# A change to a kernel

A Trainium2 kernel in raw Bass. Each change is traced through the code before it is run; then its result is given, and at the end why.

## The inputs

From the reference program:

~~~python
D_MODEL = 1024
BATCH = 1
SEQ = 512
DEPTH = 2
HEAD_DIM = 64
H_A = D_MODEL // HEAD_DIM
KV_A = 4
G_A = H_A // KV_A
WINDOW_A = 128
BLOCK_A = 128
H_B = D_MODEL // HEAD_DIM
DILATED_GROUPS = ((128, 1), (512, 4), (2048, 16))
N_GROUPS_B = len(DILATED_GROUPS)
BLOCK_B = 64
D_FF = -(-8 * D_MODEL // (3 * 256)) * 256
RMS_EPS = 1e-6
NEG = -1e30
DEPTH_2 = 1
CTX_LEN = 256
GRID_W = 64
H_M = 8
D_HM = 64
W_M = H_M * D_HM
H_R = 8
D_HR = 64
W_R = H_R * D_HR
MIX_W = W_M + W_R
W_LORA = 64
A_LORA = 64
G_LORA = 128
CONV_K = 3
CONV_CH = 2 * W_M + 3 * W_R
SECTION_WIDTHS = (W_M, W_M, W_R, W_R, W_R, W_M, W_M, 4 * H_M, W_LORA, W_LORA, A_LORA, G_LORA)
IN_COLS = sum(SECTION_WIDTHS)
SPLIT_POINTS = tuple(int(v) for v in np.cumsum(SECTION_WIDTHS)[:-1])
CHUNK = 64
N_GROUPS = 4
E_PER_GROUP = 8
N_EXPERTS = N_GROUPS * E_PER_GROUP
TOP_K_IN_GROUP = 2
D_EXPERT = 512
MOE_BLOCK = 256
ALPHA = (2.0 * DEPTH_2) ** 0.25
BETA = (8.0 * DEPTH_2) ** -0.25
DECAY_SCALE = math.exp(-0.5)
def setup_inputs(seed=0):
    out = dict(first_inputs(seed))
    for name, value in second_inputs(seed + 1).items():
        if name != "x":
            out[name + "_2"] = value
    return out
def setup_inputs(seed=0):
    import zlib
    import numpy as np
    out = dict(_drawn_inputs(seed))
    spreads = {}
    factors = {'norm_mix': 3.337,
     'sink_a': 21.344,
     'ctx_2': 3.955,
     'c_ctx_2': 3.542,
     'm_bias_i_2': 14.157,
     'm_bias_f_2': 2.698,
     'm_norm_w_2': 4.641,
     'r_kk_2': 138.409,
     'r_ka_2': 3.158,
     'r_norm_w_2': 4.119,
     'r_norm_b_2': 19.394,
     'ln2_b_2': 2.823,
     'rt_g_b_2': 19.681,
     'rt_e_b_2': 14.563}
    for name, (base, spread) in spreads.items():
        noise = np.random.default_rng([zlib.crc32(name.encode()), seed]).standard_normal(out[name].shape)
        drawn = base * np.exp(spread * noise) if base else spread * noise
        out[name] = jnp.asarray(drawn.astype(out[name].dtype))
    for name, factor in factors.items():
        out[name] = (out[name] * factor).astype(out[name].dtype)
    return out
~~~

## The kernel

This version passes the check below. Parts that the changes do not touch are left out, as marked.

~~~python
import itertools
from contextlib import ExitStack, contextmanager, nullcontext
import numpy as np
import concourse.bass as bass
from concourse import mybir
F32 = mybir.dt.float32
F32R = mybir.dt.float32r
U32 = mybir.dt.uint32
FLAG = mybir.dt.bfloat16
ALU = mybir.AluOpType
ACT = mybir.ActivationFunctionType
AX = mybir.AxisListType
P = 128
D = 1024
DC = D // P
# ... lines 16 to 18 left out
HEADS = 16
D_FF = -(-8 * D // (3 * 256)) * 256
FC = D_FF // P
BLOCKS = 16
UNIT = BLOCKS * P
RING = 4
# ... lines 25 to 30 left out
U_V_B = 3 * DC * DC // BLOCKS
U_QK_B = 3
WARM_UP = 24
class Weights:
    def __init__(self, ring, stream, loaded, used, hi_ready, lo_ready, units):
        self.ring, self.stream, self.loaded, self.used, self.units = ring, stream, loaded, used, units
# ... lines 37 to 42 left out
    def write_hi(self, act, j, i):
        n = self.at + i
        act.wait_ge(self.loaded[n % RING], 16 * (j + (n // RING + 1)))
# ... lines 46 to 48 left out
    def write_hi_by(self, dve, i):
        n = self.at + i
        dve.wait_ge(self.loaded[n % RING], 16 * (n // RING + 1))
# ... lines 52 to 70 left out
    def load(self, sp, n):
        sp.dma_start(self.ring[n % RING][:, :], self.stream[n]).then_inc(self.loaded[n % RING], 16)
    def refill(self, sp, i):
        n = self.at + i
        sp.wait_ge(self.used, n + 1)
        sp.dma_start(self.ring[n % RING][:, :], self.stream[n + RING]).then_inc(self.loaded[n % RING], 16)
    def feed(self, sp, units, ahead=RING, first=0, rounds=0, between=None):
        def one(j, i):
            n = self.at + i
            sp.wait_ge(self.used, j * RING + (n + 1))
            sp.dma_start(self.ring[n % RING][:, :], self.stream[j * RING + (n + RING)]).then_inc(
                self.loaded[n % RING], 16)
        last = max(0, min(units - RING + ahead, self.units - RING - self.at))
        whole = last // RING
        if between is not None:
            for i in range(rounds * RING):
                one(0, i)
            between()
        if whole > 1:
            with sp.Fori(rounds, whole) as j:
                for i in range(RING):
                    one(j, i)
        else:
            whole = 0
        for i in range(max(first, whole * RING), last):
            one(0, i)
def over(eng, count, step, body, least=2):
# ... lines 98 to 108 left out
class Core:
    def __init__(self, nc):
        self.nc, self.retired, self.open, self.kept = nc, [], None, {}
    def semaphores(self, name, names):
        if self.open is not None:
            return self.kept[name]
        fresh = [self.nc.alloc_semaphore(f"{name}_{n}") for n in names]
        if self.retired:
            self.nc.clear_and_free_semaphores(self.retired)
        self.retired = fresh
        return fresh
    @contextmanager
    def joined(self, stages):
        self.kept = {name: [self.nc.alloc_semaphore(f"{name}_{n}") for n in names] for name, names in stages}
# ... lines 123 to 131 left out
class Normed:
    NAMES = ("h_hi_ready", "h_lo_ready", "summed", "mean_ready", "root_ready", "rstd_ready", "turned", "columns_ready")
    def __init__(self, ctx, nc, c, x, h, gain, name, columns=0, fresh=False):
        self.name = name
        self.c, self.x, self.h, self.gain, self.columns, self.fresh = c, x, h, gain, columns, fresh
        self.squares = ctx.enter_context(nc.sbuf_tensor(f"{name}_squares", [P, 2, T], F32)) if fresh else None
        self.before = None
    def names(self):
        return self.NAMES + (Squares.NAMES if self.fresh else ())
    def use(self, semaphores):
        n = len(self.NAMES)
        (self.h_hi_ready, self.h_lo_ready, self.summed, self.mean_ready, self.root_ready, self.rstd_ready, self.turned,
         self.columns_ready) = semaphores[:n]
        if self.fresh:
            self.sq = Squares(self.c, self.x, self.squares, semaphores[n:n + 2])
        return semaphores[len(self.names()):]
    def gain_of(self, k):
        return self.c.cols[:, self.gain + k:self.gain + k + 1]
    def early(self, name, squares):
        self.use(self.c.semaphores(name, self.NAMES))
        self.before = squares
# ... lines 153 to 188 left out
    def mean(self, dve):
        dve.wait_ge(self.summed, 1)
        dve.tensor_scalar(self.c.rstd[:, :], self.c.bank[5], 1.0 / D, EPS, ALU.mult, ALU.add).then_inc(self.mean_ready, 1)
    def tensor(self, pe):
# ... lines 193 to 196 left out
        pe.matmul(self.c.bank[5], self.c.ones[:, :], self.c.squares[:, :], start=True, stop=True).then_inc(self.summed, 1)
# ... lines 198 to 204 left out
class Squares:
    NAMES = ("squared", "added_up")
    def __init__(self, c, x, tmp, semaphores):
        self.c, self.x, self.tmp = c, x, tmp
        self.squared, self.added = semaphores
# ... lines 210 to 223 left out
def ffn_stage(nc, c, w, h, x, name, normed, next_gain=None, ahead=1, rows=(), then=None, stored=None):
    with ExitStack() as ctx:
        def sb(n, shape, dt=F32):
            return ctx.enter_context(nc.sbuf_tensor(f"{name}_{n}", shape, dt))
        hidden = sb("hidden_hi", [P, FC, T], F32R), sb("hidden_lo", [P, FC, T], F32R)
        silu, whole = sb("silu", [P, 2, T]), sb("whole", [P, 2, T])
        squares_of = sb("squares", [P, 2, T])
        zsum = sb("zsum", [P, T]) if next_gain is not None else None
        (squares, added_up, gated, up_ready, z_added, sums_done, gate_done, silu_ready, whole_ready, hidden_hi_ready, hidden_ready, down_done,
         added) = c.semaphores(name, FFN_NAMES)
# ... lines 234 to 238 left out
        with c.block() as block:
# ... lines 240 to 254 left out
            def _(pe):
# ... lines 256 to 289 left out
                if next_gain is not None:
# ... lines 291 to 293 left out
                    pe.matmul(bank[6], c.ones[:, :], c.squares[:, :], start=True, stop=True).then_inc(sums_done, 1)
# ... lines 295 to 358 left out
class ContextNorm:
    NAMES = ("ctx_loaded", "ctx_step", "ctx_var_ready", "ctx_root_ready", "ctx_rstd_ready", "ctx_normed", "ctx_turned", "ctx_placed", "ctx_hi_ready",
             "ctx_lo_ready", "ctx_stored")
    def __init__(self, c, of, room, small, scale, shift, kept):
        self.c, self.of, self.scale, self.shift, self.kept = c, of, scale, shift, kept
        self.rows, self.src, *self.parts = room
        self.parts_of, self.stats, self.rstd = small
    def use(self, semaphores):
        (self.loaded, self.step, self.var_ready, self.root_ready, self.rstd_ready, self.normed, self.turned, self.placed, self.hi_ready,
         self.lo_ready, self.stored) = semaphores
    def load(self, sp):
        for j in range(CTX // P):
            sp.dma_start(self.rows[:, j, :], self.of[:, j, :]).then_inc(self.loaded, 16)
    def store(self, sp):
        sp.wait_ge(self.hi_ready, DC)
        sp.dma_start(self.kept[0], self.parts[0][:, :, :].bitcast(F32)).then_inc(self.stored, 16)
        sp.wait_ge(self.lo_ready, DC)
        sp.dma_start(self.kept[1], self.parts[1][:, :, :].bitcast(F32)).then_inc(self.stored, 16)
    def moments(self, dve):
        dve.wait_ge(self.loaded, 16 * (CTX // P))
# ... lines 379 to 419 left out
def out_stage(nc, c, w, o, parts, x, name, then, kept=None, context=None):
    BANKS = 7 if context else 8
    with ExitStack() as ctx:
        chunk_done, added, o_hi_ready, o_ready, x_back, squared, added_up, parts_read, *more = c.semaphores(name, None)
# ... lines 424 to 430 left out
        with c.block() as block:
            @block.sync
            def _(sp):
                if context:
                    context.load(sp)
                if kept is not None:
                    sp.wait_ge(o_ready, DC)
                    sp.dma_start(x[:, :, :], kept).then_inc(x_back, 16)
# ... lines 439 to 522 left out
def project_a_stage(nc, c, w, h, x, x_of, ident, gain, q, k_, v, scale, constants):
    KVC = 2
    bank = c.bank
    with ExitStack() as ctx:
        normed = Normed(ctx, nc, c, x, h, gain, "proj_a", columns=1, fresh=True)
        fresh = c.semaphores("proj_a", normed.names() + ("chunk_done", "copied", "v_done", "v_copied", "scale_loaded",
                                                        "constants_loaded"))
        chunk_done, copied, v_done, v_copied, scale_loaded, constants_loaded = normed.use(fresh)
        with nc.Block() as block:
            @block.sync
            def _(sp):
# ... lines 534 to 543 left out
                sp.wait_ge(constants_loaded, 16 * len(constants))
# ... lines 545 to 589 left out
            def _(dve):
# ... lines 591 to 604 left out
                        dve.tensor_tensor(k_[:, m_ - DC, :], bank[m_ % 4][:, :], c.rstd[:, :], ALU.mult).then_inc(copied, 1)
                for t in range(TT):
                    if t < TT - 1:
                        dve.wait_ge(v_done, t + 1)
                    else:
                        dve.wait_ge(w.used, w.at + U_QKV_A)
# ... lines 611 to 626 stand in the diff
        act.wait_ge(self.cond_loaded, 16)
        act.activation(room, room, ACT.Silu).then_inc(self.cond_ready, 1)
# ... lines 629 to 658 stand in the diff
        dve.wait_ge(self.summed, len(self.steps))
        dve.wait_ge(self.bias_loaded, 16)
        mod, mod1, both = self.mod, self.mod1, self.both
        step = chain_of(dve, self.step)
        step(dve.tensor_tensor(mod[:, :, 0], mod[:, :, 0], mod[:, :, 1], ALU.add), False)
        step(dve.tensor_tensor(mod1[:, 0:both, 0], mod1[:, 0:both, 0], mod1[:, 0:both, 1], ALU.add))
        step(dve.tensor_tensor(mod[:, :, 0], mod[:, :, 0], self.bias[:, :], ALU.add), False)
        step(dve.tensor_tensor(mod[:, 0:both, 1], mod1[:, 0:both, 0], self.bias[:, 0:both], ALU.add))
        step(dve.tensor_scalar(mod1[:, :, 0], mod[:, :, 0], 1.0, None, ALU.add), False)
        step(dve.tensor_scalar(mod1[:, 0:both, 1], mod[:, 0:both, 1], 1.0, None, ALU.add))
class PairItem:
    def __init__(self, heads, slopes, dist, scores, values, out):
        self.heads, self.slopes, self.dist, self.scores, self.values, self.out = heads, slopes, dist, scores, values, out
        self.keys = dist.shape[-1]
ATTENTION_NAMES = ("scores_done", "biased", "negtop_ready", "sink_shifted", "prob_ready", "sunk_ready", "total_ready", "rden_ready", "prob_scaled",
                   "turned", "probT_ready", "out_done", "out_copied", "pair_chunk_done", "pair_chunk_copied")
def attention_stage(nc, c, w, items, name, sink, project=None, modulation=None, copied=()):
    N = len(items)
    WIDE = max(i.keys for i in items)
    DEEP = 2 if WIDE <= T else 1
# ... lines 679 to 681 left out
    with ExitStack() as ctx:
        def sb(n, shape):
            return ctx.enter_context(nc.sbuf_tensor(f"{name}_{n}", shape, F32))
        prob = sb("prob", [P, SB, 2, WIDE])
        probT = sb("probT", [P, 2, WIDE])
        top, negtop, den, sunk, total, rden = (sb(n, [P, N, 2]) for n in ("top", "negtop", "den", "sunk", "total", "rden"))
        (scores_done, biased, negtop_ready, sink_shifted, prob_ready, sunk_ready, total_ready, rden_ready, prob_scaled,
         turned, probT_ready, out_done, out_copied, pair_chunk_done, pair_chunk_copied) = c.semaphores(name, ATTENTION_NAMES)
        if modulation:
            modulation.place(ctx, nc)
        O = c.bank[6]
        per = project.chunks if project else 0
        pairs = project.pairs if project else 0
        in_pair = N // pairs if pairs else N + 1
        def S(i, half):
            return c.bank[2 * half + i % 2] if DEEP == 2 else c.wide[half]
# ... lines 698 to 719 left out
        with c.block() as block:
# ... lines 721 to 730 left out
            def _(pe):
# ... lines 732 to 772 left out
                for i in range(N + LAG + 1):
                    chunks = chunks_after(i)
                    if i < N:
                        it = items[i]
                        if i >= DEEP:
                            pe.wait_ge(biased, 2 * (i - DEEP) + 2)
# ... lines 779 to 784 left out
                    for chunk in chunks[:-1]:
                        pair_chunk(*chunk)
                    if LAG + 1 <= i:
                        values(i - LAG - 1)
                    for chunk in chunks[-1:]:
                        pair_chunk(*chunk, range(DC // 2))
                    if LAG <= i < N + LAG:
                        transposes(i - LAG, 0)
                    for chunk in chunks[-1:]:
                        pair_chunk(*chunk, range(DC // 2, DC))
# ... lines 795 to 797 left out
            def _(dve):
# ... lines 799 to 805 left out
                    dve.reciprocal(rden[:, i, :], src[:, i, :]).then_inc(rden_ready, 1)
                    dve.wait_ge(rden_ready, i + 1)
                    keys = items[i].keys
                    for half in HALVES:
                        dve.tensor_scalar(prob[:, i % SB, half, 0:keys], prob[:, i % SB, half, 0:keys], rden[:, i, half:half + 1], None,
                                          ALU.mult).then_inc(prob_scaled, 1)
# ... lines 812 to 818 stand in the diff
                for j in range(per):
                    project.copy(dve, w, 0, j, pair_chunk_done, pair_chunk_copied)
                    if j >= 1:
                        sums(2)
                for i in range(N + LAG + 1):
                    if i < N:
# ... lines 825 to 828 left out
                        for half in HALVES:
                            dve.tensor_tensor_reduce(prob[:, i % SB, half, 0:it.keys], S(i, half)[:, 0:it.keys], it.dist, -it.slopes[half],
                                                     -3e38, ALU.add, ALU.max, top[:, i, half:half + 1]).then_inc(biased, 1)
                        dve.wait_ge(biased, 2 * i + 2)
                        dve.tensor_scalar(negtop[:, i, :], top[:, i, :], -1.0, None, ALU.mult).then_inc(negtop_ready, 1)
                        if sink is not None:
                            at = it.heads[0]
# ... lines 836 to 860 stand in the diff
                        modulation.finish(dve)
                    if i == N:
                        w.write_hi_by(dve, project.units if project else 0)
                    if i == N + 1:
                        if project:
                            dve.wait_ge(w.lo_ready, w.split_at(w.at + project.units))
                        w.write_lo(dve, 0, project.units if project else 0)
            @block.scalar
            def _(act):
# ... lines 870 to 873 left out
                def write_hi(n):
                    w.write_hi(act, 0, n)
                    if n >= 2:
                        w.refill(act, n - 2)
                for j in range(0, per, 2):
                    write_hi(j // 2 + 1)
                for i in range(N + LAG):
# ... lines 881 to 889 left out
                    due = [unit_of(*chunk) for chunk in chunks_after(i)]
# ... lines 891 to 908 left out
def attention_a_items(q, k_, v, dist, o):
    items = []
    for m in range(DC):
        heads = [m // 4 * 8 + m % 4 + 4 * half for half in range(2)]
        kvs = [m // 4 * 2 + half for half in range(2)]
        rows = [slice(half * DH, (half + 1) * DH) for half in range(2)]
        for b in range(TT):
            first, last = max(0, b - 1), min(TT, b + 2)
# ... lines 917 to 927 left out
def attention_b_items(qk, v, dist, o):
    items = []
    for m in range(DC):
        heads = [2 * m, 2 * m + 1]
        rows = [slice(half * DH, (half + 1) * DH) for half in range(2)]
        cols = [slice(h * DH, (h + 1) * DH) for h in heads]
        buf = qk[m % 2]
        for r in range(TT):
# ... lines 936 to 943 left out
            items.append(PairItem(heads, [slopes()[h] for h in heads], dist[:, r, :], scores, values,
                                  o[:, m, :].rearrange("p (i r) -> p r i", r=4)[:, r, :]))
    return items
class ProjectB:
    chunks, pairs, units = 6, DC, U_QK_B * DC
    def __init__(self, c, h, qk, scale):
        self.c, self.h, self.qk, self.scale = c, h, qk, scale
# ... lines 951 to 954 left out
    def copy(self, eng, w, pair, j, done, copied):
        n = pair * self.chunks + j
# ... lines 957 to 960 left out
        src, dst, rstd = self.bank_of(pair, j), self.qk[pair % 2][:, j, :], self.c.rstd[:, :]
        if j != 1:
            src, rstd = (v.rearrange("p (i r) -> p r i", r=4) for v in (src, rstd))
            dst = dst.rearrange("p (r i) -> p r i", r=4)
        if j % 2 == 0:
            eng.scalar_tensor_tensor(out=dst, in0=src, scalar=self.scale[:, pair:pair + 1], in1=rstd, op0=ALU.mult, op1=ALU.mult).then_inc(copied, 1)
# ... lines 967 to 973 stand in the diff
        copied_act, copied_dve, dist_loaded, dist_ready, constants_loaded = c.semaphores("v_b", V_B_NAMES)
        def columns(n, t):
            return c.rstd_columns[:, min(n // 2, 1), t:t + 1]
        with c.block() as block:
            @block.sync
            def _(sp):
                sp.wait_ge(x_added, DC)
                sp.dma_start(whole_dist[:, :, :], dist[1]).then_inc(dist_loaded, 16)
# ... lines 982 to 989 stand in the diff
                for n in range(w.split, U_V_B + 1):
                    w.write_lo(pool, 0, n)
            @block.tensor
            def _(pe):
                for n in range(6):
# ... lines 995 to 1016 left out
            def _(act):
                w.write_hi(act, 0, 1)
                normed.root(act)
                modulation.silu(act, cond)
                for n in range(6):
# ... lines 1022 to 1030 left out
                    if n == 2:
                        act.wait_ge(dist_loaded, 16)
                        act.copy(dist[0], whole_dist[:, :, :]).then_inc(dist_ready, 1)
            @block.vector
            def _(dve):
                normed.vector(dve)
                for n in range(6):
                    dve.wait_ge(w.used, w.at + 2 * n + 2)
# ... lines 1039 to 1044 stand in the diff
MC = DM // P
NH = 8
CTX = 256
TA = CTX + T
TAT = TA // P
GRID_W = 64
# ... lines 1051 to 1059 left out
E_GROUPS, E_EACH = 4, 8
# ... lines 1061 to 1065 left out
class Entry:
    NAMES = ("zeroed", "mean_ready", "floor_ready", "power_ready", "power_root_ready", "x_scale_ready", "centered", "squared", "square_summed", "power_turned",
             "var_ready", "var_root_ready", "scale_ready", "scaled", "placed", "h_hi_ready", "h_lo_ready", "x_ready", "loaded", "stored")
    def __init__(self, c, x, kept, h, room, gain, scale, shift, pads, loads):
        self.c, self.x, self.kept, self.h, self.scale, self.shift, self.pads, self.loads = c, x, kept, h, scale, shift, pads, loads
        self.z, self.sq = room[:, 0:DC, :], room[:, DC:DC + 2, :]
        self.mean, self.floor, self.x_scale, self.z_scale = (room[:, DC + 2 + n, :] for n in range(4))
        self.gain = lambda k: c.cols[:, gain + k:gain + k + 1]
    def use(self, semaphores):
        (self.zeroed, self.mean_ready, self.floor_ready, self.power_ready, self.power_root_ready, self.x_scale_ready, self.centered, self.squared,
         self.square_summed, self.power_turned, self.var_ready, self.var_root_ready, self.scale_ready, self.scaled, self.placed, self.h_hi_ready, self.h_lo_ready,
         self.x_ready, self.loaded, self.stored) = semaphores
    def load(self, sp):
        for to, of in self.loads:
            sp.dma_start(to, of).then_inc(self.loaded, 16)
    def store(self, sp):
        sp.wait_ge(self.x_ready, DC)
        sp.dma_start(self.kept, self.x[:, :, :]).then_inc(self.stored, 16)
    def finish(self, sp):
        sp.wait_ge(self.loaded, 16 * len(self.loads))
# ... lines 1086 to 1149 left out
ORDER = ([0, 1, 2, 3, 4, 5], [1, 0, 5, 4, 3, 2])
SIDE = (0, 32)
# ... lines 1152 to 1159 left out
    def step(ins, wait=True):
# ... lines 1161 to 1167 left out
class Gates:
# ... lines 1169 to 1174 left out
        g.bm, g.rows = self.b, (self.low, self.reset, self.m)
    def use(self, semaphores):
        (self.dve_step, self.neg_ready, self.exp_ready, self.ln_ready, self.pre_ready, self.post_ready, self.turned, self.cleared) = semaphores
# ... lines 1178 to 1188 left out
    def begin(self, dve):
        self.step = chain_of(dve, self.dve_step)
        low, b, lf = self.of(self.low), self.of(self.b), self.u.lf[0:GR, :]
        dve.wait_ge(self.cleared, 6)
        self.step(dve.tensor_scalar(low, lf, 0.0, None, ALU.min))
        dve.scalar_tensor_tensor(out=b, in0=low, scalar=2.0, in1=lf, op0=ALU.mult, op1=ALU.subtract).then_inc(self.neg_ready, 1)
# ... lines 1195 to 1209 left out
    def edges(self, dve):
# ... lines 1211 to 1214 left out
        for d in range(2):
            side = slice(SIDE[d], SIDE[d] + NH)
            last = self.m[side, ends[d]]
# ... lines 1218 to 1248 left out
def project_in_stage(nc, c, w, h, u, pads, entry, gates, constants):
    items = PROJECTED
    VALUE_BANKS = [c.bank[n] for n in (6, 7, 0, 1, 2, 3)]
    chunk_done, copied, convolved, v_copied_act, v_copied_dve, silu_done, ones_written, constants_loaded, blank, *rest = c.semaphores(
# ... lines 1253 to 1271 left out
    with nc.Block() as block:
        @block.sync
        def _(sp):
# ... lines 1275 to 1281 left out
            sp.wait_ge(constants_loaded, 16 * len(constants))
# ... lines 1283 to 1292 left out
        def _(pe):
# ... lines 1294 to 1299 left out
            pe.wait_ge(entry.loaded, 16 * len(entry.loads))
# ... lines 1301 to 1335 left out
        def _(act):
# ... lines 1337 to 1343 left out
            act.wait_ge(entry.loaded, 16 * len(entry.loads))
            for n, (kind, m) in enumerate(items):
# ... lines 1346 to 1366 left out
                elif kind == "mixed":
# ... lines 1368 to 1370 left out
                    for dst, at in ((u.li, 0), (u.lf, 64)):
                        for side in SIDE:
                            to, of = slice(side, side + NH), slice(at + side, at + side + NH)
                            act.activation(dst[to, CTX:TA], lat(n)[of, :], ACT.Identity, bias=u.bias[of, :])
                            last = act.activation(dst[to, 0:CTX], con(n)[of, :], ACT.Identity, bias=u.bias[of, :])
                    last.then_inc(copied, 1)
# ... lines 1377 to 1438 left out
def gates_stage(nc, c, u, g, constants):
    cols_copied, spread, spread_copied, constants_loaded = c.semaphores("gates", ("cols_copied", "spread", "spread_copied", "constants_loaded"))
    with nc.Block() as block:
        @block.sync
        def _(sp):
            for to, of in constants:
                sp.dma_start(to, of).then_inc(constants_loaded, 16)
            sp.wait_ge(constants_loaded, 16 * len(constants))
# ... lines 1447 to 1468 left out
def mlstm_stage(nc, c, u, g, hsum):
    with ExitStack() as ctx:
        def sb(n, shape):
            return ctx.enter_context(nc.sbuf_tensor(f"ml_{n}", shape, F32))
# ... lines 1473 to 1479 left out
        (k_turned, k_copied, kw_ready, gain_done, state_step, bm_spread, masked, exp_ready, qk_done, sc_ready, out_done,
         den_step, h_ready, h_added, sq_ready, square_summed, safe_ready) = c.semaphores("ml", (
             "k_turned", "k_copied", "kw_ready", "gain_done", "state_step", "bm_spread", "masked", "exp_ready", "qk_done",
             "sc_ready", "out_done", "den_step", "h_ready", "h_added", "sq_ready", "square_summed", "safe_ready"))
        steps = [(d, p, ORDER[d][p]) for p in range(TAT) for d in range(2)]
# ... lines 1485 to 1491 left out
        with nc.Block() as block:
# ... lines 1493 to 1573 left out
            def _(dve):
# ... lines 1575 to 1577 left out
                def mask(n):
                    d, p, t = steps[n]
                    for q in range(2):
# ... lines 1581 to 1584 left out
                        for e in range(4):
                            row = SIDE[d] + 2 * e + q
# ... lines 1587 to 1648 left out
def rwkv_prepare_stage(nc, c, u, r, f, rates_of, mask_loads, ident, begun):
    N = 2 * MC
    RB = 2
    with ExitStack() as ctx:
        def sb(n, shape):
            return ctx.enter_context(nc.sbuf_tensor(f"rp_{n}", shape, F32))
# ... lines 1655 to 1684 left out
        def sums(i):
            return c.wide[i % 2][:, :].rearrange("p (h x) -> p h x", h=2)[:, :, 0:3 * (P + 2)].rearrange("p h (j t) -> p h j t", t=P + 2)
# ... lines 1687 to 1923 left out
def rwkv_stage(nc, c, r, f, masks, hsum, mixed, mo, room):
    with ExitStack() as ctx:
        def sb(n, shape, dt=F32):
            return ctx.enter_context(nc.sbuf_tensor(f"rw_{n}", shape, dt))
# ... lines 1928 to 1941 left out
        S, S2 = [sb(f"S{d}", [P, MC, DH]) for d in both], [sb(f"S2{d}", [P, MC, DH]) for d in both]
# ... lines 1943 to 1948 left out
        loaded = fresh[0:2], fresh[2:4]
# ... lines 1950 to 1952 left out
        norm_step, var_ready, root_ready, normed, turned, mixed_ready, x_taken, root_inverted = fresh[2 * len(names):]
# ... lines 1954 to 2417 left out
class HeadNorm:
    NAMES = ("hn_heads_ready", "hn_summed", "hn_centered", "hn_squared", "hn_square_summed", "hn_var_ready", "hn_root_ready", "hn_rstd_ready",
             "hn_gain_ready", "hn_spread", "hn_shift_ready", "hn_scaled", "hn_gained", "hn_mixed_ready", "x_back")
    def __init__(self, ctx, nc, c, mixed, g, bonus):
# ... lines 2422 to 2424 left out
        self.rstd = ctx.enter_context(nc.sbuf_tensor("hn_rstd", [P, T], F32))
# ... lines 2426 to 2484 left out
class RowNorm:
    NAMES = ("norm_step", "measured", "root_ready")
# ... lines 2487 to 2491 left out
    def begin(self, dve):
        self.step = chain_of(dve, self.norm_step)
        self.step(dve.memset(self.eps[:, :], LN_EPS))
# ... lines 2495 to 2509 left out
def route_stage(nc, c, w, o, x, kept, g, bonus, rows, hT, consts, loads, route, tokens, tail_loads, tail_loaded, tail_rows, pair_rows, out, places):
    NR = E_GROUPS + EXPERTS
    rt, rt_bias, iota, earlier, pairs = consts
    with ExitStack() as ctx:
        def sb(n, shape, dt=F32):
            return ctx.enter_context(nc.sbuf_tensor(f"rt_{n}", shape, dt))
        L, flags = sb("L", [P, TT, EXPERTS]), sb("flags", [P, 2, P], FLAG)
        normed, h = route.normed, route.tokens
        lg8, top, idx, idxf = sb("lg8", [P, TT, 8]), sb("top", [P, TT, 8]), sb("idx", [P, TT, 8], U32), sb("idxf", [P, 2, TT])
        eg, sums, group = sb("eg", [P, TT, E_GROUPS]), sb("sums", [P, TT, 8]), sb("group", [P, TT])
# ... lines 2520 to 2542 left out
        before, total = counts[:, 0:TT * EXPERTS], counts[:, TT * EXPERTS:]
        logits, SLOTS_AT = c.bank[2][:, 0:TT * NR], c.bank[1][:, 0:2 * P]
        TURN = c.wide[0], c.wide[2]
        with nc.Block() as block:
# ... lines 2547 to 2655 left out
            def _(dve):
# ... lines 2657 to 2704 left out
                dve.tensor_tensor(sums[:, :, 2], top[:, :, 1], top[:, :, 0], ALU.subtract).then_inc(gap_ready, 1)
# ... lines 2706 to 2749 left out
            def _(act):
# ... lines 2751 to 2781 left out
                act.activation(sums[:, :, 3], sums[:, :, 2], ACT.Exp).then_inc(odds_ready, 1)
# ... lines 2783 to 2793 left out
class Tail:
    def __init__(self, sb, route, both, rows, rows_loaded, pair_rows, out, squares, semaphores):
        self.route, self.x, self.both, self.rows, self.rows_loaded, self.pair_rows, self.out = route, route.normed, both, rows, rows_loaded, pair_rows, out
        (*self.loaded, self.grown, self.shared, self.combined, self.summed, self.squared, self.mean_ready, self.root_ready, self.finished, self.placed,
         self.stored) = semaphores
        self.sums, self.neg, self.rstd, self.eps = sb("tail_sums", [P, TT, 2]), sb("tail_neg", [P, TT]), sb("tail_rstd", [P, TT]), sb("tail_eps", [P, 1])
        self.squares = squares
    def sync(self, sp):
        for t in range(TT):
            sp.dma_start(self.both[t], self.pair_rows[2 * P * t:2 * P * (t + 1), :].rearrange("(p n) d -> p n d", n=2)).then_inc(self.loaded[t], 16)
# ... lines 2804 to 2813 left out
    def scalar(self, act):
        def share(t):
            act.wait_ge(self.loaded[t], 16)
# ... lines 2817 to 2831 left out
    def vector(self, dve):
        gate, scale, shift = self.rows
        def combine(t):
            low, high = slice(0, T), slice(T, D)
            first, second, x = self.both[t][:, 0, :], self.both[t][:, 1, :], self.x[:, t, :]
            dve.wait_ge(self.loaded[t], 16)
# ... lines 2838 to 2844 left out
            dve.tensor_tensor_reduce(x[:, high], x[:, high], first[:, high], 1.0, 0.0, ALU.add, ALU.add, self.sums[:, t, 1:2]).then_inc(self.summed, 1)
# ... lines 2846 to 2848 left out
            dve.tensor_tensor_reduce(x[:, low], x[:, low], first[:, low], 1.0, 0.0, ALU.add, ALU.add, self.sums[:, t, 0:1]).then_inc(self.summed, 1)
            dve.wait_ge(self.summed, 2 * t + 2)
            dve.tensor_scalar(self.neg[:, t:t + 1], self.sums[:, t, 0:1], self.sums[:, t, 1:2], -1.0 / D, ALU.add, ALU.mult).then_inc(self.mean_ready, 1)
# ... lines 2852 to 2869 left out
def experts_of(nc, c, w, route, tokens, pair_rows, tail_rows, rows_loaded, out, sb, places, tokens_stored, logits_done, blank_ready, semaphores):
# ... lines 2871 to 2876 left out
    rows, results = route.tokens, at("results", "results", [P, 2, D])
# ... lines 2878 to 2881 left out
    (gathered0, gathered1, gathered2, gathered3, scattered0, scattered1, index_ready, hi_ready, unit_used, x_turned, x_hi_ready, x_ready, silu_ready,
     hidden_ready, h_turned, h_hi_ready, h_ready, low_read, high_read, rounds_ready, slots_ready, *of_tail) = semaphores
# ... lines 2884 to 2890 left out
    def steps(eng, r, step):
# ... lines 2892 to 2897 left out
    def hi(act, e, at):
        n = base + at
        act.wait_ge(w.loaded[n % RING], 24 * e + 16 * (n // RING + 1))
# ... lines 2901 to 2908 left out
    def sync(sp):
        rounds = rounds_of(sp)
        with sp.Fori(0, rounds) as r:
            with sp.Fori(0, ALL // RING - 1) as j:
                for i in range(RING):
                    n = base + i
                    sp.wait_ge(w.used, ALL * r + RING * j + (n + 1))
                    sp.dma_start(w.ring[n % RING][:, :], w.stream[RING * j + (n + RING)]).then_inc(w.loaded[n % RING], 16)
            for i in range(RING):
                n = base + i
                sp.wait_ge(w.used, ALL * r + (n + ALL - RING + 1))
                sp.dma_start(w.ring[n % RING][:, :], w.stream[n]).then_inc(w.loaded[n % RING], 16)
# ... lines 2921 to 3100 left out
def second_block(nc, c, w, a, x, mod, mod1, mod_rows, ctx_parts, out, upto, dump):
    with ExitStack() as block_ctx:
        def sb(n, shape, dt=F32):
            return block_ctx.enter_context(nc.sbuf_tensor(n, shape, dt))
# ... lines 3105 to 3108 left out
        route.normed = nc.alloc_sbuf_tensor_at("y2", [P, TT, D], F32, offset=kept_at)
        route.tokens = nc.alloc_sbuf_tensor_at("tokens_sb", [P, TT, D], F32, offset=kept_at + 4 * DC * T)
        route.slots = nc.alloc_sbuf_tensor_at("slots", [P, 2, P], U32, offset=kept_at + 4 * (DC * T + TT * D))
        tokens, pair_rows = [nc.dram_tensor(n, shape, F32, kind="Internal").ap() for n, shape in (("tokens", [T, D]), ("pair_rows_out", [2 * T, D]))]
        def at(part, which=0, plus=False):
            return lambda k: (mod1 if plus else mod)[:, part * DC + k, which:which + 1]
        with ExitStack() as mixer_ctx:
            def sm(n, shape, dt=F32):
                return mixer_ctx.enter_context(nc.sbuf_tensor(n, shape, dt))
# ... lines 3118 to 3132 left out
            with ExitStack() as in_ctx:
                def si(n, shape, dt=F32):
                    return in_ctx.enter_context(nc.sbuf_tensor(n, shape, dt))
# ... lines 3136 to 3141 left out
                with ExitStack() as m_ctx:
                    def smm(n, shape, dt=F32):
                        return m_ctx.enter_context(nc.sbuf_tensor(n, shape, dt))
# ... lines 3145 to 3149 left out
                    with ExitStack() as p_ctx:
                        def sp_(n, shape, dt=F32):
                            return p_ctx.enter_context(nc.sbuf_tensor(n, shape, dt))
                        sp_("after_v1", [P, 2 * UNIT - TAT * NH * (DH + 1)])
                        room = u.conv[:, :, :].rearrange("p m t -> p (m t)")
                        kept = nc.dram_tensor("x_mixing", [P, DC, T], F32, kind="Internal").ap()
# ... lines 3156 to 3168 left out
                        constants = [(u.pair[:, :, :], a["pair_rows"]), (u.never[:, :, :], a["never"])]
# ... lines 3170 to 3227 left out
def first_block(nc, c, w, a, x, mod, mod1, mod_rows, ctx_parts, upto, dump):
    with ExitStack() as first, ExitStack() as group:
        h = tuple(first.enter_context(nc.sbuf_tensor(n, [P, DC, T], F32R)) for n in ("h_hi", "h_lo"))
        w.hi = [first.enter_context(nc.sbuf_tensor(f"unit_hi{i}", [P, UNIT], F32R)) for i in range(2)]
        c.rstd, c.squares = (first.enter_context(nc.sbuf_tensor(n, [P, T], F32)) for n in ("rstd", "squares"))
        c.rstd_columns = first.enter_context(nc.sbuf_tensor("rstd_columns", [P, 4, TT], F32))
        with ExitStack() as layer:
            def sl(n, shape):
                return layer.enter_context(nc.sbuf_tensor(n, shape, F32))
            q, k_, v, o = sl("q_a", [P, DC, T]), sl("k_a", [P, 2, T]), sl("v_a", [P, TT, 2 * P]), sl("o_a", [P, DC, T])
            dist, sink, scale = sl("dist_a", [P, 3 * P]), sl("sink", [P, HEADS]), sl("q_scale_a", [P, 2 * DC])[:, 0:DC]
            project_a_stage(nc, c, w, h, x, a["x"], a["ident"], COLS["norm_mix0"], q, k_, v, (scale, a["q_scale_a"]),
                            [(dist[:, :], a["dist_a"]), (sink[:, :], a["sink"].partition_broadcast(P))])
            attention_stage(nc, c, w, attention_a_items(q, k_, v, dist, o), "att_a", sink)
            normed = Normed(None, nc, c, x, h, COLS["norm_ffn0"], "ffn0")
            group.enter_context(c.joined([("out_a", OUT_NAMES), ("ada", Modulation.NAMES), ("ffn0_norm", Normed.NAMES), ("ffn0", FFN_NAMES),
                                          ("v_b_norm", Normed.NAMES), ("v_b", V_B_NAMES), ("att_b", ATTENTION_NAMES)]))
            out_stage(nc, c, w, o, h, x, "out_a", normed)
        rows = [(mod_rows[n].rearrange("(k p) -> p k", p=P), source[:, part * DC:(part + 1) * DC, 0])
                for n, source, part in ((GATE1, mod, 2), (SHIFT2, mod, 3), (SCALE2, mod1, 4), (GATE2, mod, 5))]
        cond_kept = nc.dram_tensor("cond_kept", [2, D], F32, kind="Internal").ap()
        of_values = Normed(None, nc, c, x, h, COLS["norm_mix1"], "v_b", columns=2)
        _, x_added = ffn_stage(nc, c, w, h, x, "ffn0", normed, then=of_values)
        modulation = Modulation(nc, c, a["cond_rows"], cond_kept, a["ada"], a["ada_b"], mod, mod1)
        with ExitStack() as layer:
            def sl(n, shape, dt=F32):
                return layer.enter_context(nc.sbuf_tensor(n, shape, dt))
            v_at = -(-nc.sbuf_base // 32) * 32
            v = sl("v_b", [P, 3, TT, D])
            kept, o = nc.dram_tensor("x_kept", [P, DC, T], F32, kind="Internal").ap(), x
# ... lines 3258 to 3264 stand in the diff
            group.enter_context(c.joined([("out_b", OUT_NAMES + ContextNorm.NAMES), ("ffn1_norm", Normed.NAMES), ("ffn1", FFN_NAMES)]))
            room = [nc.alloc_sbuf_tensor_at(n, shape, dt, offset=v_at + 4 * D * 2 * i)[:, :, :]
                    for i, (n, shape, dt) in enumerate((("ctx_tokens", [P, 2, D], F32), ("ctx_scaled", [P, DC, CTX], F32),
                                                        ("ctx_hi", [P, DC, CTX], F32R), ("ctx_lo", [P, DC, CTX], F32R)))]
            small = sl("ctx_parts_of", [P, 2, 2, 6]), sl("ctx_stats", [P, 2, 2]), sl("ctx_rstd", [P, 2])
            context = ContextNorm(c, a["ctx"], room, small, lambda k: mod1[:, DC + k, 1:2], lambda k: mod[:, k, 1:2], ctx_parts)
            out_stage(nc, c, w, o, h, x, "out_b", normed, kept=kept, context=context)
# ... lines 3272 to 3276 left out
def program(nc, a, out, upto=99, dump=None):
    with ExitStack() as ctx:
        def sb(n, shape, dt=F32):
            return ctx.enter_context(nc.sbuf_tensor(n, shape, dt))
# ... lines 3281 to 3296 left out
        w = Weights(ring, a["weights"], [nc.alloc_semaphore(f"loaded{i}") for i in range(RING)],
                    nc.alloc_semaphore("used"), nc.alloc_semaphore("unit_hi_ready"), nc.alloc_semaphore("unit_lo_ready"), units)
# ... lines 3299 to 3309 left out
        mod, mod1 = sb("mod", [P, 6 * DC, 2]), sb("mod1", [P, 6 * DC, 2])
# ... lines 3311 to 3348 left out
def second_block_units(i):
# ... lines 3350 to 3356 left out
    chunks = {"mixed": mixed, "lw": np.concatenate([lw_f, lw_b], 1), "lg": lg, "mo": mo, "conv": w_in[:, :5 * DM]}
# ... lines 3358 to 3391 left out
    before = [i[:, None] < i[None, :], i[:, None] > i[None, :]]
# ... lines 3393 to 3412 left out
def arrays_of(i):
# ... lines 3414 to 3416 left out
    of = lambda name: i[name + "_2"][0].reshape(-1)
# ... lines 3418 to 3426 left out
    constants = mixer_constants()
# ... lines 3428 to 3461 left out
~~~

## The check

Each version is built for the chip and then run in the instruction-level simulator with its race detector on. The run must end, and the outputs must be finite and agree with the reference within bounds. A version can fail by a data race, a semaphore race, a deadlock, NaN or inf, wrong values, a read of memory that it has not written, or a refusal by the build. The simulator fills memory that was never written with NaN and refuses most reads of bytes that still belong to an earlier tile. The race detector takes semaphore waits and drains, with what follows from them, as order. Queue order serves between TensorE's matmuls and transposes, except in the row-tile case below; on another engine it does not order a compute instruction's write after an earlier compute instruction's read, whatever the distance. It also counts as data races, when nothing orders them, two engines on one PSUM bank and 32-partition quadrant, reads included; two matmuls from different row tiles of one tiling mode into one bank and quadrant; and two Pool instructions in which different Q7 cores both read or both write the same 16 partitions, the cores being counted from each operand's start partition. A wait on an engine's compute instruction covers its earlier compute instructions. Most reads of SBUF or PSUM bytes last written under another tensor's name are refused, padding included.

## Change 1, to the kernel above

~~~diff
--- before.py
+++ after.py
@@ -611,16 +611,17 @@
                     dve.tensor_scalar(v[:, t, :], bank[4 + t][:, 0:2 * P], c.rstd_columns[:, 0, t:t + 1], None, ALU.mult).then_inc(v_copied, 1)
     w.end(U_QKV_A)
 class Modulation:
-    NAMES = ("cond_loaded", "cond_ready", "cond_stored", "row_loaded0", "row_loaded1", "bias_loaded", "ada_loaded0", "ada_loaded1", "ada_summed", "mod_step")
-    DEEP, WIDE = 2, D // 2
+    NAMES = ("cond_loaded", "cond_ready", "cond_stored", "row_loaded0", "row_loaded1", "bias_loaded", "ada_loaded0", "ada_loaded1", "ada_summed", "mod_step",
+             "ada_early0", "ada_early1", "ada_early2", "ada_early3", "ada_early4", "ada_early5")
+    DEEP, WIDE, EARLY = 2, D // 2, 6 * DC
     def __init__(self, nc, c, cond, kept, ada, ada_b, mod, mod1):
         self.c, self.cond, self.kept, self.ada, self.ada_b, self.mod, self.mod1 = c, cond, kept, ada, ada_b, mod, mod1
         self.n_out, self.both = 6 * DC, 2 * DC
         self.steps = [(f, m) for f in range(4) for m in range(self.n_out if f < 2 else self.both)]
         self.first = [n for n, (f, m) in enumerate(self.steps) if m == 0]
-        (self.cond_loaded, self.cond_ready, self.cond_stored, *self.row_loaded, self.bias_loaded, self.loaded0, self.loaded1, self.summed,
-         self.step) = c.semaphores("ada", self.NAMES)
-        self.row_loaded, self.loaded = self.row_loaded, (self.loaded0, self.loaded1)
+        (self.cond_loaded, self.cond_ready, self.cond_stored, row_loaded0, row_loaded1, self.bias_loaded, self.loaded0, self.loaded1, self.summed,
+         self.step, *self.early_loaded) = c.semaphores("ada", self.NAMES)
+        self.row_loaded, self.loaded = (row_loaded0, row_loaded1), (self.loaded0, self.loaded1)
     def load_cond(self, sp, room):
         sp.dma_start(room, self.cond).then_inc(self.cond_loaded, 16)
     def silu(self, act, room):
@@ -629,30 +630,48 @@
     def store_cond(self, sp, room):
         sp.wait_ge(self.cond_ready, 1)
         sp.dma_start(self.kept, room).then_inc(self.cond_stored, 16)
+    def row(self, sp, f):
+        sp.dma_start(self.rows[f % 2][:, :], self.kept[f // 2, f % 2 * self.WIDE:(f % 2 + 1) * self.WIDE].partition_broadcast(P)).then_inc(
+            self.row_loaded[f % 2], 16)
+    def begin(self, sp, normed, room):
+        self.rows, self.room = [self.c.squares], room
+        sp.wait_ge(self.cond_stored, 16)
+        sp.wait_ge(normed.summed, 1)
+        self.row(sp, 0)
+    def load_early(self, sp, first, last):
+        deep = len(self.early_loaded)
+        for n in range(first, min(last, self.EARLY)):
+            if n >= deep:
+                sp.wait_ge(self.summed, n - deep + 1)
+            sp.dma_start(self.room[:, n % deep, :], self.ada[n, :, 0:self.WIDE]).then_inc(self.early_loaded[n % deep], 16)
+    def vector_early(self, dve, n):
+        deep = len(self.early_loaded)
+        if n == 0:
+            dve.wait_ge(self.row_loaded[0], 16)
+        dve.wait_ge(self.early_loaded[n % deep], 16 * (n // deep + 1))
+        chunk = self.room[:, n % deep, :]
+        dve.tensor_tensor_reduce(chunk, chunk, self.c.squares[:, :], 1.0, 0.0, ALU.mult, ALU.add, self.mod[:, n, 0:1]).then_inc(self.summed, 1)
     def place(self, ctx, nc):
         def sb(n, shape):
             return ctx.enter_context(nc.sbuf_tensor(f"ada_{n}", shape, F32))
         self.rows = [self.c.squares, sb("row", [P, self.WIDE])]
         self.chunk, self.bias = sb("chunk", [P, self.DEEP, self.WIDE]), sb("bias", [P, self.n_out])
     def load(self, sp):
-        def row(f):
-            sp.dma_start(self.rows[f % 2][:, :], self.kept[f // 2, f % 2 * self.WIDE:(f % 2 + 1) * self.WIDE].partition_broadcast(P)).then_inc(
-                self.row_loaded[f % 2], 16)
-        sp.wait_ge(self.cond_stored, 16)
-        row(0)
-        row(1)
+        self.row(sp, 1)
         sp.dma_start(self.bias[:, :], self.ada_b).then_inc(self.bias_loaded, 16)
         for n, (f, m) in enumerate(self.steps):
-            if n >= self.DEEP:
+            if n < self.EARLY:
+                continue
+            if n >= self.EARLY + self.DEEP:
                 sp.wait_ge(self.summed, n - self.DEEP + 1)
             sp.dma_start(self.chunk[:, n % self.DEEP, :], self.ada[m, :, f % 2 * self.WIDE:(f % 2 + 1) * self.WIDE]).then_inc(self.loaded[n % self.DEEP], 16)
             if f in (1, 2) and m == self.DEEP:
-                row(f + 1)
+                self.row(sp, f + 1)
     def vector(self, dve, n):
         f, m = self.steps[n]
         if m == 0:
             dve.wait_ge(self.row_loaded[f % 2], 16 * (f // 2 + 1))
-        dve.wait_ge(self.loaded[n % self.DEEP], 16 * (n // self.DEEP + 1))
+        dve.wait_ge(self.loaded[n % self.DEEP], 16 * ((n - self.EARLY) // self.DEEP + 1))
         chunk, to = self.chunk[:, n % self.DEEP, :], (self.mod if f < 2 else self.mod1)
         dve.tensor_tensor_reduce(chunk, chunk, self.rows[f % 2][:, :], 1.0, 0.0, ALU.mult, ALU.add, to[:, m, f % 2:f % 2 + 1]).then_inc(self.summed, 1)
     def finish(self, dve):
@@ -812,7 +831,7 @@
                 def copy_out(i):
                     dve.wait_ge(out_done, i + 1)
                     dve.tensor_copy(items[i].out, O[:, 0:P]).then_inc(out_copied, 1)
-                summed = iter(range(len(modulation.steps) if modulation else 0))
+                summed = iter(range(modulation.EARLY, len(modulation.steps)) if modulation else ())
                 def sums(count):
                     for n in itertools.islice(summed, count):
                         modulation.vector(dve, n)
@@ -836,25 +855,18 @@
                             dve.tensor_tensor(sunk[:, i, :], sink[:, at:it.heads[1] + 1:it.heads[1] - at], top[:, i, :],
                                               ALU.subtract).then_inc(sink_shifted, 1)
                     chunks = chunks_after(i)
-                    if chunks:
-                        sums(1)
                     out_first = len(PT(i, 1)) == 2
                     if i >= LAG + 1 and out_first:
                         copy_out(i - LAG - 1)
                     if 0 <= i - LAG + 1 < N:
                         scale_of(i - LAG + 1)
-                    if len(chunks) == 1:
-                        sums(1)
                     for chunk in chunks[:-1]:
                         project.copy(dve, w, *chunk, pair_chunk_done, pair_chunk_copied)
-                        sums(2)
+                        sums(1)
                     if i >= LAG + 1 and not out_first:
                         copy_out(i - LAG - 1)
-                    if chunks:
-                        sums(1)
                     for chunk in chunks[-1:]:
                         project.copy(dve, w, *chunk, pair_chunk_done, pair_chunk_copied)
-                    if len(chunks) == 2:
                         sums(2)
                     if modulation and i == N - 2:
                         assert next(summed, None) is None
@@ -967,7 +979,7 @@
         else:
             eng.tensor_tensor(dst, src, rstd, ALU.mult).then_inc(copied, 1)
 V_B_NAMES = ("copied_act", "copied_dve", "dist_loaded", "dist_ready", "constants_loaded")
-def values_b_stage(nc, c, w, h, x, v, dist, constants, normed, x_added, modulation):
+def values_b_stage(nc, c, w, h, x, v, dist, constants, normed, x_added, modulation, room):
     with ExitStack() as ctx:
         whole_dist = ctx.enter_context(nc.sbuf_tensor("whole_dist", [P, TT, WIDE_B], F32))
         cond = ctx.enter_context(nc.sbuf_tensor("cond", [2, D], F32))[:, :]
@@ -982,8 +994,14 @@
                 for to, of in constants:
                     sp.dma_start(to, of).then_inc(constants_loaded, 16)
                 modulation.load_cond(sp, cond)
-                w.feed(sp, U_V_B)
+                w.refill(sp, 0)
                 modulation.store_cond(sp, cond)
+                w.refill(sp, 1)
+                modulation.begin(sp, normed, room)
+                modulation.load_early(sp, 0, 6)
+                for n in range(2, U_V_B):
+                    w.refill(sp, n)
+                    modulation.load_early(sp, 6 + 5 * (n - 2), 6 + 5 * (n - 1))
                 sp.wait_ge(constants_loaded, 16 * len(constants))
             @block.gpsimd
             def _(pool):
@@ -1039,6 +1057,8 @@
                     for t in range(2, 4):
                         dve.tensor_scalar(v[:, n // 2, t, n % 2 * T:(n % 2 + 1) * T], c.bank[n % 2 * 4 + t][:, :], columns(n, t), None,
                                           ALU.mult).then_inc(copied_dve, 1)
+                    for k in range(10 * n, min(10 * (n + 1), modulation.EARLY)):
+                        modulation.vector_early(dve, k)
     w.end(U_V_B, 1)
     return copied_act, copied_dve
 DM = 512
@@ -3258,7 +3278,7 @@
             qk = [sl(f"qk{i}", [P, 6, T]) for i in range(2)]
             dist, scale = sl("dist_b", [P, TT, WIDE_B], mybir.dt.bfloat16), sl("q_scale_b", [P, 2 * DC])[:, 0:DC]
             copied = values_b_stage(nc, c, w, h, x, v, (dist[:, :, :], a["dist_b"]), [(scale, a["q_scale_b"]), (kept, x[:, :, :])], of_values, x_added,
-                                    modulation)
+                                    modulation, qk[1])
             attention_stage(nc, c, w, attention_b_items(qk, v, dist, o), "att_b", None, ProjectB(c, h, qk, scale), modulation=modulation, copied=copied)
             group.close()
             normed = Normed(None, nc, c, x, h, COLS["norm_ffn1"], "ffn1")
~~~

### Trace

1. The diff in order.
 - `Modulation.NAMES` gains six `ada_early` semaphores and `EARLY = 6 * DC` = 48; the unpacking changes.
 - New `row`, `begin`, `load_early` and `vector_early` use `c.squares`, a `room` tile and `mod[:, n, 0:1]`.
 - `load` drops the `cond_stored` wait and `row(0)`, and skips n < 48; `vector` rebases its `loaded` count.
 - The attention DVE stream sums only steps 48 onward, with fewer calls.
 - `values_b_stage` takes `room` = `qk[1]`. SP uses explicit refills interleaved with early loads, and DVE runs `vector_early`.

2. Names. The first ten entries of NAMES match the ten named targets, and the starred target takes six, so `deep` = 6. `qk1` is [P, 6, T] with T = 512 and `WIDE` = D // 2 = 512, so slot n % 6 fits. `c.squares` is [P, 512]. The operands of `tensor_tensor_reduce` are SBUF F32 on VectorE, as before. Six semaphores join a group of roughly seventy, against the 256 on the core, of which some are reserved.

3. Steps. f = 0 covers n = 0..47, f = 1 covers 48..95, f = 2 covers 96..111 and f = 3 covers 112..127. So n < 48 is exactly f = 0, m = n, and `ada[n, :, 0:WIDE]` with `mod[:, n, 0:1]` matches the old indices.

4. Are refills lost? `U_V_B` = 3·8·8/16 = 12. `feed` gave last = 12, so it refilled 0..11. The new code calls `refill` for 0, 1, then 2..11. Waits `n + 1` and sources `n + RING` are identical.

5. Does the row load clobber `c.squares` while it is still needed? PE reads it in `pe.matmul(self.c.bank[5], ..., self.c.squares...)`, which increments `summed`. `begin` waits `normed.summed` ≥ 1, and the writers of `squares` precede that matmul. It also waits `cond_stored` ≥ 16 before reading `kept`, so the DRAM data has landed. The printed later load into it is row 2 only.

6. Is `qk1` free so early? Its bytes may lie over ffn0's `hidden`, `silu`, `whole` or `squares` tiles, as the stages share one block. The norm needs x after the down matmuls; its sums of squares feed the `summed` matmul. PE's reads of `hidden` precede that matmul in the same stream, and the gating reads precede `hidden`. The wait on `summed` therefore covers them.

7. Early slots. SP loads 0..5 without a wait. n = 6 waits the modulation's `summed` ≥ 1, n = 47 waits ≥ 42. DVE waits 16·(n//6 + 1): n = 0 gives 16, n = 6 gives 32, n = 47 gives 128 on semaphore 5, which receives 8 DMAs. A slot's next DMA follows the DVE instruction that waited for the last one, so only one DMA per semaphore is in flight.

8. Can SP and DVE lock each other? At DVE n = 0 chunks 0..9 are needed. Chunks 6..10 follow `refill(2)`, which waits `used` ≥ at+3, that is PE unit 2 in output chunk 1. That chunk uses banks 4..7, and bank 5 is released by `mean`, which precedes DVE's loop. Chunk 10 waits `summed` ≥ 5, already given. Chunks 11..15 need at most 10, which DVE n = 0 supplies.
 - DVE n = 1 needs up to 19. Chunks 16..20 follow `used` ≥ at+5, unit 4 of output chunk 2, whose banks 0..3 were released by the n = 0 copies placed ahead of the sums. Unit 4 was loaded by `refill(0)`.
 - DVE n = 3 needs 39; chunks 36..40 follow at+9, unit 8, loaded by `refill(4)`, with the n = 2 copies done.
 - DVE n = 4 takes 40..47; chunks 46 and 47 follow at+11, unit 10, loaded by `refill(6)`, with the n = 3 copies done. DVE n = 5 has range(50, 48), empty.
 The split is on ACT and Pool, so DVE's stall does not hold it in the printed lines. No cycle appears.

9. Can SP stall in `begin` before the norm matmul? Units 0..3 are preloaded and 4, 5 come from refills 0 and 1. The norm's bank 5 belongs to output chunk 1, and DVE needs the columns before its n = 0 copies, which PE needs for chunk 2 (units 4, 5). So `summed` must come without `refill(2)`. The PE lines are left out.

10. When does `ProjectB.copy` overwrite `qk[1]`? Pair 1 writes it, in DVE's item loop after `dve.wait_ge(biased, 2 * i + 2)`. That wait is on later DVE instructions and covers all `vector_early` instructions before them, so the write-after-read on DVE is ordered by a semaphore, not queue order. The DMA writes were all waited by DVE. Pair 0 writes `qk[0]`.

11. Late loads. n = 48 and 49 go unwaited into the `ada_chunk` slots, as n = 0 and 1 did. n = 50 waits `summed` ≥ 49. DVE at n = 48 waits `loaded[0]` ≥ 16, at n = 50 ≥ 32, at n = 127 16·(79//2 + 1) = 640 on `loaded[1]`, which receives 40 DMAs. Row 1 goes to `rows[1]` at 16. Row 2 is issued at n = 50 after `summed` ≥ 49, so all f = 0 reads of `squares` are over; DVE then waits 32. Row 3 is issued at n = 98 after ≥ 97, past all f = 1 reads.
 The removed `cond_stored` wait stands earlier in the SP stream, in `begin`.

12. Does `begin` leave a one-element `rows`? `place` sets two elements before the attention block. Were block bodies deferred, this would fail, but `w.end(U_V_B, 1)` moves `w.at` right after the block while bodies read `self.at`, so bodies run at once.

13. Does the assert at i = N - 2 hold? Steps left: 128 - 48 = 80. The prologue has 6 chunks, five with `sums(2)`: 10. Seven further pairs have 6 chunks over 4 items. `chunks_after` is left out, but the old code distinguishes lengths 1 and 2. Two of each per pair give 2·2 + 2·3 = 10, times 7 = 70. The sum is exactly 80. The old rule gave 2·3 + 2·6 = 18 per pair, 136 ≥ 128, consistent. The last pair's chunks must precede its first item, 28, so i = 30 finds the iterator empty. `finish` waits 128, which DVE reaches.

14. Weighing. The riskiest new access is the early DMA into `qk[1]` and `c.squares`; `sp.wait_ge(normed.summed, 1)` closes its front and the DVE wait on `biased` the back of `qk[1]`. The remaining doubt is the hidden distribution behind the exact 80, and hidden PE lines. The forecast is that the version passes.

Verdict before the run: it passes the check (chance of passing: 88 in 100).

### Result

The version passed the check.

## Why change 1 passed

A near version failed with a data race:

~~~text
RaceCondition: Single-core race (core 0)
WRITE(ring3) without proper synchronization with prior op WRITE(ring_lo3_52) which is Pool instruction #53, but this WRITE is only synchronized with Pool instructions through #51. The current op is SDMA packets on HWDGE queue of SP (qSPDynamicHW) engines 0,1,2,3,4,5,6,7,8,9,10,11,12,13,14,15 (#104 on engine 0).
Prior Instruction I-4401 :  PL TensorTensor wait:S[unit_hi_ready]>=52 out=[dt.float32r@ring_lo3_52_set:[[2048, 128], [1, 2048]]] in=[dt.float32@ring3_set:[[2048, 128], [1, 2048]], dt.float32@unit_hi1_set:[[2048, 128], [1, 2048]]] op=AluOpType.subtract  update:S[unit_lo_ready]++1
[cut]
~~~

From that version to this one:

~~~diff
--- before.py
+++ after.py
@@ -995,11 +995,11 @@
                     sp.dma_start(to, of).then_inc(constants_loaded, 16)
                 modulation.load_cond(sp, cond)
-                w.feed(sp, 1)
+                w.refill(sp, 0)
                 modulation.store_cond(sp, cond)
-                w.feed(sp, 2, first=1)
+                w.refill(sp, 1)
                 modulation.begin(sp, normed, room)
                 modulation.load_early(sp, 0, 6)
                 for n in range(2, U_V_B):
-                    w.feed(sp, n + 1, first=n)
+                    w.refill(sp, n)
                     modulation.load_early(sp, 6 + 5 * (n - 2), 6 + 5 * (n - 1))
                 sp.wait_ge(constants_loaded, 16 * len(constants))
~~~

The riskiest place was the SP weight stream, because `w.feed(sp, U_V_B)` had to be cut into single refills between the early loads. `w.refill(sp, n)` issues one load, behind `sp.wait_ge(self.used, n + 1)` (there `n` includes `self.at`). The slot's last user has then finished, and the Pool write of its low part comes before that use.

The near version called `w.feed(sp, n + 1, first=n)`. In `feed`, `last` is n + 1 and `whole` is `last // RING`. For n = 7 to 10, `whole` is 2, so `with sp.Fori(rounds, whole) as j:` runs with `rounds` = 0 and issues units 0 to 7 whatever `first` is; for n = 11, `whole` is 3 and it issues units 0 to 11. The calls n = 7 to 11 emit 7 + 8 + 8 + 8 + 11 = 42 surplus loads. Their waits, at most `w.at` + 11, cover only earlier users of the slots.

The message fits: an SP write of `ring3` is ordered only through Pool #51, while Pool #53 writes `ring_lo3_52` in those bytes. Which surplus load it was is not named; likely a slot-3 one from this loop. The deciding rule comes from the code of `feed`; the message confirms the missing order. The single call in the kernel before the change was safe, because its loop emitted each of the 12 units once.

The early tiles are held by `sp.wait_ge(normed.summed, 1)` and by `self.summed` per slot.

On a chip. No chip run of this version is shown, and a pass in the simulator leaves that open.

The trace in hindsight. Step 4 decided the stream: 12 refills with the same waits and sources, and it stands. It did not look at the loop inside `feed` that made single `feed` calls unsafe, which this version avoids. Step 8's schedule and step 13's count of 80 recompute correctly. Steps 5, 6, 9, 10 and 13 leaned on left-out lines: the writers of `squares`, the reads of the tiles under `qk[1]`, the PE norm and `chunks_after`. The pass settles the doubt of step 9 for the simulator: SP's wait on `normed.summed` is met without `refill(2)`. It likewise confirms that the assert of step 13 holds.

To carry over. When one bulk refill call is split into calls for single units, expand the helper's loop bounds for every call: a start argument that only the tail loop reads leaves earlier loads to be issued again, behind waits already met, whenever the main loop runs.
